# A change to a kernel

A Trainium2 kernel in raw Bass. Each change is traced through the code before it is run; then its result is given, and at the end why.

## The inputs

From the reference program:

~~~python
D_MODEL = 1024
BATCH = 1
SEQ = 256
DEPTH = 2
D_CONV = D_MODEL // 2
D_POOL = D_MODEL // 2
CONV_K = 31
POOL_WINDOWS = (2, 4, 8, 16)
N_POOL_GROUPS = len(POOL_WINDOWS)
POOL_GROUP = D_POOL // N_POOL_GROUPS
POOL_OUT_GROUP = D_MODEL // N_POOL_GROUPS
N_BRANCHES = 2
D_IN = 2 * D_CONV + D_POOL + N_BRANCHES * D_MODEL
N_EXPERT_GROUPS = 4
EXPERTS_PER_GROUP = 8
N_EXPERTS = N_EXPERT_GROUPS * EXPERTS_PER_GROUP
TOP_K = 2
D_EXPERT = D_MODEL // 4
N_MOD = 6
EPS = 1e-6
HEAD_DIM = 64
N_HEADS = D_MODEL // HEAD_DIM
SWA_Q_HEADS = N_HEADS // 2
SWA_KV_HEADS = max(1, SWA_Q_HEADS // 4)
MOBA_HEADS = N_HEADS - SWA_Q_HEADS
SWA_WIDTH = SWA_Q_HEADS * HEAD_DIM
SWA_KV_WIDTH = SWA_KV_HEADS * HEAD_DIM
MOBA_WIDTH = MOBA_HEADS * HEAD_DIM
MIX_WIDTH = SWA_WIDTH + MOBA_WIDTH
IN_COLS = SWA_WIDTH + 2 * SWA_KV_WIDTH + 3 * MOBA_WIDTH
SWA_WINDOW = 128
SWA_BLOCK = 128
MOBA_BLOCK = 256
MOBA_TOPK = 3
MOBA_Q_CHUNK = 128
T5_BUCKETS = 32
T5_MAX_DIST = 128
N_MOD_2 = 9
def setup_inputs(seed=0):
    out = dict(first_inputs(seed))
    for name, value in second_inputs(seed + 1).items():
        if name != "x":
            out[name + "_2"] = value
    return out
def setup_inputs(seed=0):
    import zlib
    import numpy as np
    out = dict(_drawn_inputs(seed))
    spreads = {}
    factors = {'conv_b': 4.547,
     'conv_ln_g': 3.743,
     'conv_ln_b': 7.085,
     'b_conv_out': 5.677,
     'b_router_group': 27.118,
     'b_router_expert': 6.597,
     'mix_b_in_2': 5.396,
     'attn_sinks_2': 4.4,
     'group_gain_2': 7.184,
     'ada_b_2': 2.836}
    for name, (base, spread) in spreads.items():
        noise = np.random.default_rng([zlib.crc32(name.encode()), seed]).standard_normal(out[name].shape)
        drawn = base * np.exp(spread * noise) if base else spread * noise
        out[name] = __import__('jax').numpy.asarray(drawn.astype(out[name].dtype))
    for name, factor in factors.items():
        out[name] = (out[name] * factor).astype(out[name].dtype)
    return out
~~~

## The kernel

This version passes the check below. Parts that the changes do not touch are left out, as marked.

~~~python
import math
from contextlib import ExitStack
import numpy as np
import concourse.bass as bass
from concourse import mybir
F32 = mybir.dt.float32
F32R = mybir.dt.float32r
ALU = mybir.AluOpType
ACT = mybir.ActivationFunctionType
X = mybir.AxisListType.X
P = 128
T = 256
D = 1024
KD = D // P
TH = T // P
L = 2
EPS = 1e-6
DC = 512
KC = DC // P
TAPS = 31
PAD = TAPS - 1
WINDOWS = (2, 4, 8, 16)
UPAD = 16
GRP = 4
EPG = 8
NE = GRP * EPG
NL = GRP + NE
HD = 64
NH = 16
SWA = 8
WIN = 128
BUCKETS = 32
MAX_DIST = 128
NEG = -1e30
UNITS_FF = 2816 // 256
RING = 4
BUF = 3 * KD * 256
COLS = 768
AC = COLS // P
ARENA = 10560
WINDOWS_MAX = T // P
SLOTS = GRP * P
AHEAD = 3
# ... lines 44 to 48 left out
AHEAD_AT = {26: 0, 29: 1, 30: 2}
AHEAD_SUM = {28: 0, 30: 1, 31: 2}
# ... lines 51 to 58 left out
PIECE = 1024
SPLITS = 3
PIECES_FF = 6 * UNITS_FF
HIGHS = 4
def up_piece(e, j):
    return j + (4 + 6 * (e - 1) if e else 0)
def down_piece(e, j):
    return j + (8 + 6 * e if e < NE - 1 else 4 + 6 * e)
PIECES_1 = down_piece(NE - 1, 2)
WIN_GROUPS = [[0, 2, 1], [3, 4, 5], [6, 7, 8], [9, 10, 11], [12, 13]]
# ... lines 69 to 75 left out
ROW_LOADS = 9
SMALL_1, SMALL_2 = 4, 5
NAMES = ("vec_t vec ada_acc ada_sum ada_mod sq sum std rstd hn h proj ev v conv ln1 lnc lnq ln2 lnd lnr lnz lns "
# ... lines 79 to 81 left out
    def __getattr__(self, name):
        return self[name]
def build(nc, a, out, scratch):
    with ExitStack() as ctx:
        def sb(name, shape):
            return ctx.enter_context(nc.sbuf_tensor(name, shape, F32))
        def sem(name):
            return ctx.enter_context(nc.semaphore(name))
# ... lines 90 to 103 left out
        ident = sb("ident", [P, P])
        ones = sb("ones", [P, P])
        eps = sb("eps", [P, 1])
        invc = sb("invc", [P, KC, UPAD])
# ... lines 108 to 119 left out
        before = sb("before", [P, P])
        ahead = sb("ahead", [P, AHEAD * AC])
        cnext = sb("cnext", [P, KD])
        most = ctx.enter_context(nc.sbuf_tensor("most", [1, 1], mybir.dt.int32))
        cslot = sb("cslot", [P, WINDOWS_MAX, NE])
        stat = sb("stat", [P, 4, 8])
        ps = ctx.enter_context(nc.psum_tensor("ps", [P, 8, 512], F32))
# ... lines 127 to 132 left out
        def carve(at, *shape):
            n = int(np.prod(shape))
            v = arena[:, at:at + n]
            if len(shape) == 2:
                v = v.rearrange("p (a b) -> p a b", a=shape[0])
            return v, at + n
# ... lines 139 to 149 left out
        gsel, _ = carve(at, WINDOWS_MAX, TH * SLOTS)
# ... lines 151 to 188 left out
        S = Named(**{n: s for n, s in zip(NAMES, cleared)})
# ... lines 190 to 192 left out
            def __init__(self, eng, s):
                self.eng, self.s, self.n = eng, s, 0
            def __call__(self, ins):
                self.n += 1
                ins.then_inc(self.s, 1)
            def wait(self):
                self.eng.wait_ge(self.s, self.n)
            def link(self, ins):
                self(ins)
                self.wait()
        def turn(blk, l, unit):
            return l * ((UNITS_1, UNITS_2)[blk] // RING) + (0, L * UNITS_1 // RING)[blk] + unit // RING
        def wait_landed(eng, blk, l, unit, extra=0, parts=(0, 1)):
            for part in parts:
                eng.wait_ge(landed[unit % RING][part], (turn(blk, l, unit) + extra + 1) * (32, 16)[part])
        def release(eng, unit, parts=(0, 1)):
            for part in parts:
                eng.sem_inc(free[unit % RING][part], 1)
        def units_in(u):
            return u - 1 if u >= AHEAD else 1
        def boundary(eng, own, n, clears=False):
            eng.drain().then_inc(arrived, 1)
            if clears:
                eng.wait_ge(arrived, (n + 1) * 4)
                eng.sem_inc(all_in, 1)
                first, last = cleared[0].num, cleared[-1].num
                assert last - first == len(cleared) - 1
                eng.sem_clear(range(first, last + 1))
                eng.drain().then_inc(layer_go, 1)
            eng.wait_ge(layer_go, n + 1)
            own.n = 0
        def w3(unit):
            return ring[:, unit % RING, :].rearrange("p (g k n) -> p g k n", g=3, k=KD)
        def wada(unit):
            return ring[:, unit % RING, :].rearrange("p (k n) -> p k n", k=KD)
        def wdown(unit):
            return ring[:, unit % RING, 2 * KD * 256:].rearrange("p (c n) -> p c n", c=2)
        def piece(unit, n):
            if n < 4:
                return w3(unit)[:, 0:2, 2 * n:2 * n + 2, :]
            return wdown(unit)[:, n - 4, :]
        def piece_of(n):
            if n < 4:
                return 0, n
            i, j = divmod(n - 4, 6)
            if i == NE - 1:
                return i, 4 + j
            return (i + 1, j) if j < 4 else (i, j)
        def low_piece(unit, j):
            r = ring_lo[:, unit % RING, :]
            if j < 4:
                return r.rearrange("p (g k n) -> p g k n", g=3, k=KD)[:, 0:2, 2 * j:2 * j + 2, :]
            return r[:, 2 * KD * 256:].rearrange("p (c n) -> p c n", c=2)[:, j - 4, :]
        def high_piece(slot, j, view=None):
            v = wsg[slot][:] if view is None else wsg[slot][:].bitcast(view)
            return v.rearrange("p (g k n) -> p g k n", g=2, k=2) if j < 4 else v
        def split_part(slot, part, n, view=None):
            v = wsp[:, slot, part, :]
            v = v if view is None else v.bitcast(view)
            return v.rearrange("p (g k n) -> p g k n", g=2, k=2) if n < 4 else v
        def row(v, blk_rows, name, i=0, n=1):
            at = blk_rows[name][0] + i
            return v[:, at:at + n]
        vA, vB = vec[:, 0, :], vec[:, 1, :]
        @block.sync
        def _(sp):
            def acquire(blk, l, unit, extra=0, parts=(0, 1)):
                for part in parts:
                    sp.wait_ge(free[unit % RING][part], turn(blk, l, unit) + extra + 1)
            def send(unit, i, dst, src):
                sp.dma_start(dst, src).then_inc(landed[unit % RING][i // 2], 16)
            def kpn(w, cols, k0=0, k1=KD):
                return w[:, k0 * P:k1 * P, cols].rearrange("a (k p) n -> p (a k) n", p=P)
            THIRDS = ((0, 3), (3, 6), (6, 8))
            def ada_columns(unit, w, l, cols):
                for i, (k0, k1) in enumerate(THIRDS):
                    send(unit, i, wada(unit)[:, k0:k1, :], kpn(w[bass.ds(l, 1)], cols, k0, k1))
            def ada_unit(blk, l, w, u, extra=0, col=None):
                unit = (ADA_1, ADA_2)[blk][u]
                acquire(blk, l, unit, extra)
                ada_columns(unit, w, l, slice(u * COLS, (u + 1) * COLS) if col is None else bass.ds(col, COLS))
# ... lines 274 to 288 left out
            def group_unit(blk, l, unit, w, groups):
                acquire(blk, l, unit)
                wl = w[bass.ds(l, 1)]
                i = 0
                for g, col in enumerate(groups):
                    cols = slice(col * 256, (col + 1) * 256)
                    last = g == len(groups) - 1
                    parts = ((0, KD),) if not last or len(groups) == 3 else (
                        ((0, 4), (4, 8)) if len(groups) == 2 else THIRDS)
                    for k0, k1 in parts:
                        send(unit, i, w3(unit)[:, g, k0:k1, :], kpn(wl, cols, k0, k1))
                        i += 1
            def expert_unit(blk, l, unit, e, extra=0):
                acquire(blk, l, unit, extra, (0,))
                n = KD * 256
                for g, w in enumerate((a.w_expert_gate, a.w_expert_up)):
                    send(unit, g, ring[:, unit % RING, g * n:(g + 1) * n], w[bass.ds(l, 1), bass.ds(e, 1)].rearrange(
                        "a b (p k) n -> p (a b k n)", k=KD))
                acquire(blk, l, unit, extra, (1,))
                send(unit, 2, ring[:, unit % RING, 2 * n:], a.w_expert_down[bass.ds(l, 1), bass.ds(e, 1)].rearrange(
                    "a b (p c) n -> p (a b c n)", c=2))
            def ffn_unit(l, f, unit, e, extra=0):
                acquire(1, l, unit, extra, (0,))
                for g, w in enumerate((a.ffn_w_gate_2, a.ffn_w_up_2)):
                    send(unit, g, w3(unit)[:, g], w[bass.ds(l, 1), f, :, bass.ds(e * 256, 256)].rearrange(
                        "a (k p) n -> p (a k) n", p=P))
                acquire(1, l, unit, extra, (1,))
                send(unit, 2, wdown(unit), a.ffn_w_down_2[bass.ds(l, 1), f, bass.ds(e * 256, 256), :].rearrange(
                    "a (k p) n -> p (a k) n", p=P))
            def rows_1(l):
                lc = bass.ds(l, 1)
                def rows(name, src):
                    at, n = ROWS_1[name]
                    sp.dma_start(stg[at:at + n, 0, :], src[lc, :].rearrange("a (k p) -> (a k) p", p=P)
                                 ).then_inc(rows_in, 16)
# ... lines 324 to 335 left out
                def put(dst, src):
                    sp.dma_start(dst, src).then_inc(rows_in, 16)
# ... lines 338 to 348 left out
            def next_rows(blk, l):
                with sp.If(l < L - 1):
                    sp.wait_ge(rows_read, l + L * blk + 1)
                    (rows_1, rows_2)[blk](nc.s_assert_within(l + 1, 1, L - 1, skip_runtime_bounds_check_because=
                                                             "this way is taken only where l < L - 1"))
                if blk == 0:
                    with sp.Else():
                        sp.wait_ge(rows_read, L)
                        rows_2(0)
# ... lines 358 to 404 left out
                for e in range(NE - RING, NE):
                    if e == NE - 1:
                        next_rows(0, l)
                    if EXPERT_1[e] - 1 in AHEAD_1:
                        ahead_unit(0, l, AHEAD_1.index(EXPERT_1[e] - 1))
                    expert_unit(0, l, EXPERT_1[e], e)
            with sp.Fori(0, L) as l:
                ffn_unit(l, 0, FFN_2A[0], 0)
                ffn_unit(l, 0, FFN_2A[1], 1)
                sp.wait_ge(layer_go, l + L + 2)
                lc = bass.ds(l, 1)
                def put(dst, src):
                    sp.dma_start(dst, src).then_inc(small[1], 16)
                mb = a.mix_b_in_2
                put(vbias[:, 0:P], mb[lc, 640:768].to_broadcast([P, P]))
                put(vbias[:, P:384], mb[lc, 1792:2048].to_broadcast([P, 256]))
                put(vbias[:, 384:640], mb[lc, 2048:2304].to_broadcast([P, 256]))
                put(sinks[:, 0:4], a.attn_sinks_2[lc, 0:4].to_broadcast([P, 4]))
                put(sinks[:, 4:8], a.attn_sinks_2[lc, 4:8].to_broadcast([P, 4]))
                with sp.Fori(0, 2) as i:
                    for j in range(4):
                        ada_unit(1, l, a.ada_w_2, 3 + j, i * 2, (i * 4 + 3 + j) * COLS)
                        ffn_unit(l, 0, FFN_2A[2 + j], i * 4 + 2 + j, i * 2)
                ada_unit(1, l, a.ada_w_2, 11)
                ffn_unit(l, 0, FFN_2A[10], 10)
                for u in range(3):
                    group_unit(1, l, MIX_2[u], a.mix_w_in_2, [3 * u, 3 * u + 1, 3 * u + 2])
                group_unit(1, l, OUT_2[0], a.mix_w_out_2, [0, 1])
                group_unit(1, l, OUT_2[1], a.mix_w_out_2, [2])
                group_unit(1, l, OUT_2[2], a.mix_w_out_2, [3])
                ahead_unit(1, l, 0)
                ffn_unit(l, 1, FFN_2B[0], 0)
                for u in range(1, AHEAD):
                    ahead_unit(1, l, u)
                with sp.Fori(0, 2) as i:
                    for j in range(4):
                        ffn_unit(l, 1, FFN_2B[1 + j], i * 4 + 1 + j, i)
                for e in range(9, UNITS_FF):
                    if e == UNITS_FF - 1:
                        next_rows(1, l)
                    ffn_unit(l, 1, FFN_2B[e], e)
            sp.wait_ge(out_e, 4)
            otile = tA.rearrange("p k t -> p (k t)").rearrange("p (h d) -> p h d", h=TH)
            sp.dma_start(out[0].rearrange("(h p) d -> p h d", p=P), otile).then_inc(fin, 16)
            sp.wait_ge(fin, 16)
        @block.tensor
        def _(pe):
            own = Own(pe, pe_own)
            mm = nc.tensor.matmul
            def project(dst, wk, rhs, n=KD):
                for k in range(n):
                    last = mm(dst, wk(k), rhs(k), start=(k == 0), stop=(k == n - 1))
                return last
            def hk(k):
                return h[:, k, :]
            def sum_squares(n, parts=1, bank=2):
                for k in range(KD):
                    pe.wait_ge(S.sq, 8 * n + k + 1)
                    half = k * parts // KD
                    per = KD // parts
                    last = mm(ps[:, bank, half * T:half * T + T], ones[:], tA[:, k, :],
                              start=(k % per == 0), stop=(k % per == per - 1))
                last.then_inc(S.sum, 1)
            def ada_sum(n, slot, bank, col=0):
                pe.wait_ge(S.ada_acc, n + 1)
                for c in range(AC):
                    last = mm(ps[:, bank, col + c:col + c + 1], acc[:, slot, c * P:(c + 1) * P], ones[:, 0:1],
                              start=True, stop=True)
                last.then_inc(S.ada_sum, 1)
            def vectors(n_a, n_b):
                pe.transpose(ps[:, 4, 0:n_a], stg[0:n_a, 0, :], ident[0:n_a, 0:n_a])
                pe.transpose(ps[:, 4, 128:128 + n_b], stg[0:n_b, 1, :], ident[0:n_b, 0:n_b]).then_inc(S.vec_t, 1)
                pe.wait_ge(S.vec_t, 1)
                pe.sem_inc(rows_read, 1)
            def thrice(dst, slot, n, w, v_hi, v_lo, start, stop):
                hi, lo = (w(split_part(slot, part, n)) for part in range(2))
                mm(dst, hi, v_hi, start=start, stop=False, skip_group_check=True)
                mm(dst, hi, v_lo, start=False, stop=False, skip_group_check=True)
                return mm(dst, lo, v_hi, start=False, stop=stop, skip_group_check=True)
            def gate_up(at, count, ready=None):
                for q in range(4):
                    pe.wait_ge(S.wlo, count + q + 1)
                    for k in (2 * q, 2 * q + 1):
                        if ready is not None:
                            pe.wait_ge(S.hl, ready + k + 1)
                        for c in range(2):
                            for g in range(2):
                                last = thrice(ps[:, c, g * T:(g + 1) * T], (at + q) % SPLITS, q,
                                              lambda w: w[:, g, k % 2, c * P:(c + 1) * P],
                                              hsp[:, 0, k, :], hsp[:, 1, k, :],
                                              start=(k == 0 and g == 0), stop=(k == KD - 1))
                    last.then_inc(S.wused, 1)
            def down(at, count, slot, first, final):
                for c in range(2):
                    pe.wait_ge(S.wlo, count + c + 1)
                    for d in range(KD):
                        last = thrice(ps[:, 4 + d // 2, d % 2 * T:(d % 2 + 1) * T], (at + c) % SPLITS, 4 + c,
                                      lambda w: w[:, d * P:(d + 1) * P],
                                      asp[:, slot, 0, c, :], asp[:, slot, 1, c, :],
                                      start=(first and c == 0 and d % 2 == 0), stop=(final and c == 1))
                    last.then_inc(S.wused, 1)
            def free_after(s, count, unit):
                pe.wait_ge(s, count)
                release(pe, unit)
            def experts(l, nw):
                def up(e, j0, j1):
                    unit = EXPERT_1[e]
                    if j0 == 0:
                        if nw == 2:
                            wait_landed(pe, 0, l, unit, parts=(0,))
                        need = e - 1 if nw == 1 else e
                        if need > 0:
                            pe.wait_ge(S.act, need)
                    g = e // EPG
                    for j in range(j0, j1):
                        n = up_piece(e, j)
                        if nw == 1:
                            pe.wait_ge(S.wlo, n + 1)
                        for k in (2 * j, 2 * j + 1):
                            if nw == 1:
                                hi, lo = (hsg[:, part, k, g * P:(g + 1) * P] for part in range(2))
                                w_hi = high_piece(n % HIGHS, j)[:, :, k % 2, :]
                                w_lo = low_piece(unit, j)[:, :, k % 2, :]
                                dst = ps[:, e % 2, :]
                                mm(dst, hi, w_hi, start=(k == 0), stop=False)
                                mm(dst, lo, w_hi, start=False, stop=False)
                                last = mm(dst, hi, w_lo, start=False, stop=(k == KD - 1))
# ... lines 532 to 536 left out
                def turn_act(e):
                    pe.wait_ge(S.act, e + 1)
                    if e:
                        pe.wait_ge(S.atl if nw == 1 else S.at, e)
                    if nw == 2 and e % EPG == 1 and e > EPG:
                        pe.wait_ge(S.xs, 4 * (e // EPG))
                    for w in range(nw):
                        src = act_1[:, e % 2, :] if nw == 1 else act[:, e % 2, w, :]
                        for c in range(2):
                            last = pe.transpose(ps[:, 2, (2 * w + c) * P:(2 * w + c + 1) * P],
                                                src.rearrange("p (q c) -> p c q", c=2)[:, c, :], ident[:])
                    last.then_inc(S.at_t, 1)
# ... lines 549 to 609 left out
            pe.transpose(ps[:, 4, 0:24], stg[0:24, 0, :], ident[0:24, 0:24]).then_inc(init_t, 1)
            mm(ps[0:NH, 5, 0:384], rt[0:BUCKETS, 0:NH], rt[0:BUCKETS, 16:400], start=True, stop=True
               ).then_inc(init_t, 1)
            for k in range(KD):
# ... lines 614 to 621 left out
            for i in range(NH // 2):
                if i >= 4:
                    pe.wait_ge(bias_m, i - 3)
                mm(ps[:, 4 + i % 4, :], act[:].rearrange("p a b t -> p (a b t)")[:, 0:P],
                   ring[:, 3, i * 512:(i + 1) * 512], start=True, stop=True).then_inc(init_t, 1)
            pe.wait_ge(init_t, 3 + NH // 2)
            release(pe, 3)
# ... lines 629 to 631 left out
            with pe.Fori(0, L) as l:
# ... lines 633 to 635 left out
                def ada_later(u):
                    pe.wait_ge(S.ada_mod, units_in(u - 1))
                    ada_sum(u - AHEAD, (u - AHEAD) % 2, 5)
                for i in range(14):
# ... lines 640 to 667 left out
                    if i == 10:
                        for c in range(KC):
                            pe.wait_ge(S.conv, c + 1)
                            last = mm(ps[:, 6, 0:T], ones[:], cv[:, c, :], start=(c == 0), stop=(c == KC - 1))
                        last.then_inc(S.ln1, 1)
                    elif i == 11:
                        for c in range(KC):
                            pe.wait_ge(S.lnq, c + 1)
                            last = mm(ps[:, 7, 0:T], ones[:], sg[:, c, :], start=(c == 0), stop=(c == KC - 1))
                        last.then_inc(S.ln2, 1)
                ada_later(3)
# ... lines 679 to 682 left out
                for g in range(KC):
                    for c in range(2):
                        last = mm(ps[:, g, c * T:(c + 1) * T], pw[:, g, c * P:(c + 1) * P], w1[:, g, UPAD:],
                                  start=True, stop=True)
                    last.then_inc(S.yb_t, 1)
                wo = ring[:, BRANCH_1 % RING, 0:4 * D].rearrange("p (k n) -> p k n", k=KC)
# ... lines 689 to 719 left out
                    last = project(ps[:, 4, hf * NL:(hf + 1) * NL], lambda k: h[:, k, hf * P:(hf + 1) * P],
                                   lambda k: wr[:, k, :])
                last.then_inc(S.log_t, 1)
                for hf in range(TH):
                    for k in range(KD):
                        at = hf * D + k * P
                        last = pe.transpose(ps[:, at // 512, at % 512:at % 512 + P], h[:, k, hf * P:(hf + 1) * P],
                                            ident[:])
                        if k % 4 == 3:
                            last.then_inc(S.ht_t, 1)
                pe.wait_ge(S.sel, 1)
                og = rt[:, 112:120].rearrange("p (h n) -> p h n", h=TH)
                mm(ps[:, 4, 0:GRP], before[:], og[:, 0, :], start=True, stop=True)
                mm(ps[:, 4, GRP:2 * GRP], before[:], og[:, 1, :], start=True, stop=False)
                mm(ps[:, 4, GRP:2 * GRP], ones[:], og[:, 0, :], start=False, stop=True)
                mm(ps[:, 4, 2 * GRP:3 * GRP], ones[:], og[:, 0, :], start=True, stop=False)
                mm(ps[:, 4, 2 * GRP:3 * GRP], ones[:], og[:, 1, :], start=False, stop=True).then_inc(S.rank, 1)
                def gather(nw):
                    for w in range(nw):
                        for g in range(GRP):
                            for hf in range(TH):
                                last = pe.transpose(ps[:, 6 + g // 2, g % 2 * T + hf * P:g % 2 * T + (hf + 1) * P],
                                                    gsel[:, w, hf, g * P:(g + 1) * P], ident[:])
                        last.then_inc(S.gt_t, 1)
                        for k in range(KD):
                            n = w * KD + k
                            if n >= 4:
                                pe.wait_ge(S.gathl if nw == 1 else S.gath, n - 3)
                            for hf in range(TH):
                                last = mm(ps[:, k % 4, :], htok[:, hf, :].rearrange("p (q k) -> p k q", k=KD)[:, k, :],
                                          gsel[:, w, hf, :],
                                          start=(hf == 0), stop=(hf == TH - 1))
                            last.then_inc(S.gath_t, 1)
                        pe.wait_ge(S.gt, 2 * w + 2)
                    pe.wait_ge(S.cs_t, 1)
                    for w in range(nw):
                        for g in range(GRP):
                            for hf in range(TH):
                                at = w * NE + g * EPG
                                last = mm(ps[:, 4, at:at + EPG], gsel[:, w, hf, g * P:(g + 1) * P],
                                          rt[:, 184 + hf * EPG:184 + (hf + 1) * EPG], start=(hf == 0),
                                          stop=(hf == TH - 1))
                    last.then_inc(S.cs, 1)
                    pe.wait_ge(S.gathl if nw == 1 else S.gath, KD * nw)
                pe.wait_ge(S.ht, 4)
                pe.wait_ge(S.route, 1)
                fullest = pe.value_load(most[0:1, 0:1], min_val=0, max_val=T)
                before_moe = own.n
                with pe.If(fullest > P):
                    gather(2)
                    experts(l, 2)
                after_moe, own.n = own.n, before_moe
                with pe.Else():
                    gather(1)
                    experts(l, 1)
                assert own.n == after_moe
                boundary(pe, own, l + 1)
            sum_squares(0)
            boundary(pe, own, L + 1)
            with pe.Fori(0, L) as l:
                sum_squares(0)
                pe.wait_ge(rows_in, (l + L + 1) * (16 * ROW_LOADS))
                vectors(NR_2, NR_3)
                for f in range(2):
                    base, pb = UNITS_FF * f, PIECES_FF * f
                    if f:
                        sum_squares(5)
                        ada_sum(9, 1, 3, 0)
                    def dn(e, at, count, done, first=False, final=False):
                        pe.wait_ge(S.act, done)
                        down(at, count, (base + e) % 2, first, final)
                    if f:
                        pe.wait_ge(S.prod, base)
                    gate_up(0, pb, KD * f)
                    pe.wait_ge(S.prod, base + 1)
                    gate_up(4, pb + 4)
                    dn(0, 8, pb + 8, base + 1, first=True)
                    if f:
                        ada_sum(10, 0, 3, AC)
                        ada_sum(11, 1, 3, 2 * AC)
                    with pe.Fori(0, 2) as i:
                        for j in range(4):
                            pe.wait_ge(S.prod, i * 4 + base + j + 2)
                            gate_up(10 + 6 * j, i * 24 + pb + 10 + 6 * j)
                            dn(1 + j, 14 + 6 * j, i * 24 + pb + 14 + 6 * j, i * 4 + base + j + 2)
                            if f == 0:
                                pe.wait_ge(S.ada_mod, i * 4 + j + units_in(2))
                                ada_sum(i * 4 + j, j % 2, 3)
                    pe.wait_ge(S.prod, base + 10)
                    gate_up(58, pb + 58)
                    dn(9, 62, pb + 62, base + 10)
                    if f == 0:
                        pe.wait_ge(S.ada_mod, units_in(10))
                        ada_sum(8, 0, 3)
                    dn(10, 64, pb + 64, base + 11, final=True)
                    sum_squares(1 if f == 0 else 6)
                    if f:
                        continue
                    sum_squares(2)
                    for k in range(KD):
                        pe.wait_ge(S.h, KD + k + 1)
                    pe.wait_ge(S.ada_mod, units_in(11))
                    def evicted(s, n):
                        pe.wait_ge(s, n)
                    def pair(bank, unit, g, c0):
                        for c in range(2):
                            last = project(ps[:, bank, c * T:(c + 1) * T],
                                           lambda k: w3(unit)[:, g, k, c * P:(c + 1) * P], hk)
                        last.then_inc(S.mm, 1)
                    m0, m1, m2 = MIX_2
                    wait_landed(pe, 1, l, m0)
                    for b in range(2):
                        for c in range(2):
                            at = (2 * b + c) * HD
                            for g in range(2):
                                last = project(ps[g * HD:(g + 1) * HD, b, c * T:(c + 1) * T],
                                               lambda k: w3(m0)[:, g, k, at:at + HD], hk)
                        last.then_inc(S.mm, 1)
                    project(ps[:, 2, 0:T], lambda k: w3(m0)[:, 2, k, 0:P], hk)
                    for hf in range(TH):
                        last = project(ps[:, 2, T + hf * P:T + (hf + 1) * P],
                                       lambda k: h[:, k, hf * P:(hf + 1) * P], lambda k: w3(m0)[:, 2, k, P:2 * P])
                    last.then_inc(S.mm, 1)
                    pe.wait_ge(S.mm, 3)
                    release(pe, m0)
                    wait_landed(pe, 1, l, m1)
                    pair(3, m1, 0, 0)
                    evicted(S.qk, 1)
                    pair(0, m1, 1, 0)
                    evicted(S.qk, 2)
                    pair(1, m1, 2, 0)
                    pe.wait_ge(S.mm, 6)
                    release(pe, m1)
                    wait_landed(pe, 1, l, m2)
                    evicted(S.vv, 1)
                    pair(2, m2, 0, 0)
                    for hf in range(TH):
                        evicted(S.qk, 4 + hf)
                        project(ps[:, 3 * (1 - hf), :], lambda k: h[:, k, hf * P:(hf + 1) * P],
                                lambda k: w3(m2)[:, 1:3, k, :]).then_inc(S.mm, 1)
                    pe.wait_ge(S.mm, 9)
                    release(pe, m2)
                    def head(i):
                        if i < SWA:
                            r = HD * (i // 4)
                            return qa[r:r + HD, i % 4, :], ka[r:r + HD, 0, :], lambda b: va[:, b, r:r + HD]
                        m = i - SWA
                        r = HD * (m % 2)
                        return qb[r:r + HD, m // 2, :], kb[r:r + HD, m // 2, :], lambda b: vb[:, b, m * HD:(m + 1) * HD]
                    evicted(S.qk, 7)
                    evicted(S.vv, 3)
                    for i in range(NH + 3):
                        if i < NH:
                            q, k, _ = head(i)
                            if i >= 2:
                                pe.wait_ge(S.sc, i - 1)
                            mm(ps[:, 4 + i % 2, 0:T], q[:, P:T], k, start=True, stop=True)
                            mm(ps[:, 4 + i % 2, T:384], q[:, 0:P], k[:, 0:P], start=True, stop=True).then_inc(S.S, 1)
                        t = i - 2
                        if 0 <= t < NH:
                            pe.wait_ge(S.p, t + 1)
                            if t >= 2:
                                pe.wait_ge(S.pt, t - 1)
                            for n, at in enumerate((T, 0, P)):
                                last = pe.transpose(ps[:, 6 + t % 2, n * P:(n + 1) * P], pr[:, t % 4, at:at + P],
                                                    ident[:])
                            last.then_inc(S.T, 1)
                        t = i - 3
                        if t >= 0:
                            _, _, v = head(t)
                            pe.wait_ge(S.pt, t + 1)
                            if t % 2 == 0 and t >= 4:
                                pe.wait_ge(S.y, t // 2 - 1)
                            r = HD * (t % 2)
                            bank = t // 2 % 2
                            mm(ps[r:r + HD, bank, 0:T], v(0), pt[:, t % 2, 0:T], start=True, stop=False)
                            mm(ps[r:r + HD, bank, P:T], v(1), pt[:, t % 2, T:384], start=False, stop=True
                               ).then_inc(S.pv, 1)
                    sum_squares(3, 2)
                    for k in range(KD):
                        pe.wait_ge(S.yn, k + 1)
                    for c in range(KD):
                        unit, g = ((OUT_2[0], c // 2), (OUT_2[1], 0), (OUT_2[2], 0))[max(0, c // 2 - 1)]
                        if c in (0, 4, 6):
                            wait_landed(pe, 1, l, unit)
                        project(ps[:, 4 + c // 2, c % 2 * T:c % 2 * T + T],
                                lambda k: w3(unit)[:, g, k, c % 2 * P:c % 2 * P + P], lambda k: yT[:, k, :]
                                ).then_inc(S.mm, 1)
                        if c in (3, 5, 7):
                            pe.wait_ge(S.mm, 9 + c + 1)
                            release(pe, unit)
                    sum_squares(4)
                boundary(pe, own, l + L + 2)
            for hf in range(TH):
                for k in range(KD):
                    at = hf * D + k * P
                    last = pe.transpose(ps[:, at // 512, at % 512:at % 512 + P], x[:, k, hf * P:(hf + 1) * P], ident[:])
                    if k % 4 == 3:
                        last.then_inc(out_s, 1)
        @block.scalar
        def _(eng):
            own = Own(eng, act_own)
            act_ = nc.scalar.activation
            def squares(n, src, ready, first, each=1):
                for k in range(KD):
                    if ready is not None:
                        eng.wait_ge(ready, first + k * each)
                    act_(tA[:, k, :], src(k), ACT.Square).then_inc(S.sq, 1)
            def root(n, width=D, bank=2, cols=T):
                eng.wait_ge(S.sum, n + 1)
                act_(std[:, 0:cols], ps[:, bank, 0:cols], ACT.Sqrt, bias=eps[:, 0:1], scale=1.0 / width
                     ).then_inc(S.std, 1)
            def shift(p, at, mods, split=False):
                eng.wait_ge(S.ada_mod, units_in(mods - 1))
                for k in range(KD):
                    eng.wait_ge(S.hn, KD * p + k + 1)
                    act_(hsp[:, 0, k, :] if split else h[:, k, :], h[:, k, :], ACT.Identity,
                         bias=mod[:, at + k:at + k + 1]).then_inc(S.h, 1)
            def xk(k):
                return x[:, k, :]
            def high(at, count, l, unit, n, extra=0):
                if n in (0, 4):
                    wait_landed(eng, 1, l, unit, extra, (n // 4,))
                if not isinstance(count, int) or count >= SPLITS:
                    eng.wait_ge(S.wused, count - SPLITS + 1)
                act_(split_part(at % SPLITS, 0, n), piece(unit, n), ACT.Identity).then_inc(S.whi, 1)
            def gate_silu(slot, count):
                eng.wait_ge(S.wused, count)
                act_(silu[:, slot, :, :], ps[:, 0:2, 0:T], ACT.Silu).then_inc(S.sil, 1)
            def high_act(slot, count, pieces=None):
                eng.wait_ge(S.prod, count)
                if pieces is not None:
                    eng.wait_ge(S.wused, pieces)
                act_(asp[:, slot, 0], silu[:, slot, :, :], ACT.Identity).then_inc(S.ph, 1)
            def gather(nw):
                for w in range(nw):
                    eng.wait_ge(S.gt_t, w + 1)
                    for j in range(2):
                        act_(gselT[:, w, 2 * j:2 * j + 2, :], ps[:, 6 + j, :].rearrange("p (g t) -> p g t", g=2),
                             ACT.Identity).then_inc(S.gt, 1)
                    for k in range(KD):
                        eng.wait_ge(S.gath_t, w * KD + k + 1)
                        act_(hsg[:, 0, k, :] if nw == 1 else hg[:, w, k, :], ps[:, k % 4, :], ACT.Identity
                             ).then_inc(S.gath, 1)
            def experts(l, nw):
                def silu_slots(e):
                    eng.wait_ge(S.wused, up_piece(e, 3) + 1)
                    if nw == 1:
                        act_(silu_1[:, e % 2, :], ps[:, e % 2, 0:256], ACT.Silu).then_inc(S.sil, 1)
                        return
                    for w in range(nw):
                        last = act_(silu[:, e % 2, w, :], ps[:, w, 0:256], ACT.Silu)
                    last.then_inc(S.sil, 1)
                def high_parts(n0, n1):
                    for n in range(n0, min(n1, PIECES_1) if nw == 1 else n0):
                        e, j = piece_of(n)
                        if j in (0, 4):
                            wait_landed(eng, 0, l, EXPERT_1[e], parts=(j // 4,))
                        if n >= HIGHS:
                            eng.wait_ge(S.wused, n - HIGHS + 1)
                        act_(high_piece(n % HIGHS, j), piece(EXPERT_1[e], j), ACT.Identity).then_inc(S.whi, 1)
                def results(e):
                    eng.wait_ge(S.wused, down_piece(e, 1) + 1)
                    for w in range(nw):
                        last = act_(yg[:, w, :].rearrange("p (n m) -> p n m", n=2), ps[:, 4 + 2 * w:6 + 2 * w, :],
                                    ACT.Identity)
                    last.then_inc(S.yg, 1)
# ... lines 987 to 1066 left out
            with eng.Fori(0, L) as l:
                squares(0, xk, None, 0)
                root(0)
                for f in range(2):
                    base, pb, units = UNITS_FF * f, PIECES_FF * f, (FFN_2A, FFN_2B)[f]
                    step = 2 - f
                    def hi(at, e, n, i=None):
                        count, extra = (pb + at, 0) if i is None else (i * 24 + pb + at, i * step)
                        high(at, count, l, units[e], n, extra)
                    for n in range(3):
                        hi(n, 0, n)
                    if f:
                        squares(5, xk, S.xp, 9)
                        root(5)
                        shift(2, 48, 12, split=True)
                    else:
                        shift(0, 0, 3, split=True)
                    hi(3, 0, 3)
                    hi(4, 1, 0)
# ... lines 1086 to 1164 left out
        def _(eng):
# ... lines 1166 to 1184 left out
            def ada_mod(u, bias_at, bank):
                eng.wait_ge(S.ada_sum, u - AHEAD + 1)
                v_.tensor_tensor(mod[:, bass.ds(u * AC, AC)], ps[:, bank, 0:AC], vA[:, bass.ds(u * AC + bias_at, AC)],
                                 ALU.add).then_inc(S.ada_mod, 1)
            def mod_ahead(bias_at):
                n = AHEAD * AC
                v_.tensor_tensor(mod[:, 0:n], ahead[:], vA[:, bias_at:bias_at + n], ALU.add).then_inc(S.ada_mod, 1)
            def keep_ahead(n, bank):
                eng.wait_ge(S.ada_sum, n)
                v_.tensor_copy(ahead[:], ps[:, bank, 0:AHEAD * AC]).then_inc(S.ada_mod, 1)
            def invert(n, cols=T):
                eng.wait_ge(S.std, n + 1)
                v_.reciprocal(rstd[:, 0:cols], std[:, 0:cols]).then_inc(S.rstd, 1)
            def normalize(n, p, scale_at, gain):
                own.link(v_.scalar_tensor_tensor(gs[:], mod[:, scale_at:scale_at + KD], 1.0, gain, ALU.add, ALU.mult))
                eng.wait_ge(S.rstd, n + 1)
                for k in range(KD):
                    v_.scalar_tensor_tensor(h[:, k, :], x[:, k, :], gs[:, k:k + 1], rstd[:, 0:T], ALU.mult, ALU.mult
                                            ).then_inc(S.hn, 1)
            def low(at, count, unit, n):
                eng.wait_ge(S.whi, count + 1)
                v_.tensor_tensor(split_part(at % SPLITS, 1, n), piece(unit, n), split_part(at % SPLITS, 0, n, F32),
                                 ALU.subtract).then_inc(S.wlo, 1)
                if n in (3, 5):
                    eng.wait_ge(S.wlo, count + 1)
                    release(eng, unit, (n // 4,))
            def product(slot, count):
                eng.wait_ge(S.sil, count)
                v_.tensor_tensor(silu[:, slot, :, :], silu[:, slot, :, :], ps[:, 0:2, T:2 * T], ALU.mult
                                 ).then_inc(S.prod, 1)
            def low_act(slot, count):
                eng.wait_ge(S.ph, count)
                v_.tensor_tensor(asp[:, slot, 1], silu[:, slot, :, :], asp[:, slot, 0].bitcast(F32), ALU.subtract
                                 ).then_inc(S.act, 1)
            def low_tokens(p, at, n):
                for k in range(KD):
                    eng.wait_ge(S.h, KD * n + k + 1)
                    v_.scalar_tensor_tensor(hsp[:, 1, k, :], h[:, k, :], mod[:, at + k:at + k + 1],
                                            hsp[:, 0, k, :].bitcast(F32), ALU.add, ALU.subtract
                                            ).then_inc(S.hl, 1)
            def copy_vectors(n_a, n_b):
                eng.wait_ge(S.vec_t, 1)
                own(v_.tensor_copy(vA[:, 0:n_a], ps[:, 4, 0:n_a]))
                own(v_.tensor_copy(vB[:, 0:n_b], ps[:, 4, 128:128 + n_b]))
                own.wait()
            v_.memset(ones[:], 1.0).then_inc(consts, 1)
            v_.memset(eps[:], EPS).then_inc(consts, 1)
            eng.wait_ge(init_t, 2)
# ... lines 1233 to 1249 left out
            keep_ahead(AHEAD, 0)
            boundary(eng, own, 0, clears=True)
            with eng.Fori(0, L) as l:
                def ada1(u):
                    ada_unit(0, l, ADA_1[u], u - AHEAD, (u - AHEAD) % 2, cvec)
                def mod1(u):
                    ada_mod(u, ROWS_1["ada"][0], 5)
# ... lines 1257 to 1266 left out
                def glu(pair):
                    eng.wait_ge(S.ev, 1 + pair)
                    v_.tensor_tensor(vpad[:, 2 * pair:2 * pair + 2, PAD:], sg[:, 2 * pair:2 * pair + 2, :],
                                     ps[:, 2 * pair, :].rearrange("p (c t) -> p c t", c=2), ALU.mult
                                     ).then_inc(S.v, 1)
                    eng.wait_ge(S.v, pair + 1)
                def conv(c):
                    own(v_.tensor_scalar(cv[:, c, :], vpad[:, c, 0:T], vB[:, c:c + 1],
                                         row(vA, ROWS_1, "conv_b", c), ALU.mult, ALU.add))
                    for j in range(1, TAPS):
                        own.wait()
                        last = v_.scalar_tensor_tensor(cv[:, c, :], vpad[:, c, j:j + T],
                                                       vB[:, j * KC + c:j * KC + c + 1], cv[:, c, :],
                                                       ALU.mult, ALU.add)
                        if j < TAPS - 1:
                            own(last)
                    last.then_inc(S.conv, 1)
# ... lines 1284 to 1340 left out
                def wide(v, n):
                    return v.unsqueeze(2).to_broadcast([P, TH, n])
                def first_of(dst, values, top, c, tmp, n):
                    own.link(v_.tensor_tensor(tmp, values, wide(top, n), ALU.is_equal))
                    for hf in range(TH):
                        own(v_.scalar_tensor_tensor(tmp[:, hf, :], tmp[:, hf, :], -64.0, iota[:, 0:n],
                                                    ALU.mult, ALU.add))
                    own.wait()
                    own.link(v_.tensor_reduce(c, tmp, X, ALU.min))
                    for hf in range(TH):
                        own(v_.tensor_scalar(tmp[:, hf, :], tmp[:, hf, :], c[:, hf:hf + 1], None, ALU.is_equal))
                    own.wait()
                    own.link(v_.tensor_copy(dst, tmp))
# ... lines 1354 to 1403 left out
                    def low_parts(n0, n1, ada=None):
                        steps = iter(range(0, KD, 2))
                        for n in range(n0, min(n1, PIECES_1) if nw == 1 else n0):
                            e, j = piece_of(n)
                            eng.wait_ge(S.whi, n + 1)
                            v_.tensor_tensor(low_piece(EXPERT_1[e], j), piece(EXPERT_1[e], j),
                                             high_piece(n % HIGHS, j, F32), ALU.subtract).then_inc(S.wlo, 1)
                            for k in steps if ada is not None else ():
                                ada(k, k + 2)
                                break
                        for k in steps if ada is not None else ():
                            ada(k, k + 2)
# ... lines 1416 to 1420 left out
                    def weigh(e):
                        eng.wait_ge(S.sil, e + 1)
                        if e >= 2:
                            eng.wait_ge(S.at_t, e - 1)
                        for w in range(nw):
                            to = act_1[:, e % 2, :] if nw == 1 else act[:, e % 2, w, :]
                            gate = silu_1[:, e % 2, :] if nw == 1 else silu[:, e % 2, w, :]
                            last = v_.scalar_tensor_tensor(to, gate, cslot[:, w, e:e + 1],
                                                           ps[:, e % 2 if nw == 1 else w, 256:512],
                                                           ALU.mult, ALU.mult)
                        last.then_inc(S.act, 1)
                    def low_turned(e):
                        eng.wait_ge(S.at, e + 1)
                        v_.tensor_tensor(act_r[:, e % 2, 1, :], ps[:, 2, 0:2 * P], act_r[:, e % 2, 0, :].bitcast(F32),
                                         ALU.subtract).then_inc(S.atl, 1)
# ... lines 1436 to 1465 left out
                            def ada(k0, k1):
                                ada_unit(0, l, ADA_1[7], 7 - AHEAD, (7 - AHEAD) % 2, cvec, 0, k0, k1)
# ... lines 1468 to 1471 left out
                            def ada(k0, k1, u=AHEAD_AT[e], n=8 - AHEAD + AHEAD_AT[e]):
                                ada_unit(0, l, AHEAD_1[u], n, n % 2, cnext, 0, k0, k1)
# ... lines 1474 to 1483 left out
                assert own.n == after_moe
                boundary(eng, own, l + 1, clears=True)
            invert(0)
            eng.wait_ge(S.rstd, 1)
            for k in range(KD):
                v_.scalar_tensor_tensor(x[:, k, :], x[:, k, :], fvec[:, k:k + 1], rstd[:, 0:T], ALU.mult, ALU.mult)
            boundary(eng, own, L + 1, clears=True)
            with eng.Fori(0, L) as l:
                def mod2(n):
                    ada_mod(n, 0, 3)
                def post(n, j, factor, gate_at, ready=None):
                    own.link(v_.scalar_tensor_tensor(gs[:], mod[:, gate_at:gate_at + KD], factor,
                                                     vA[:, 96 + 8 * j:104 + 8 * j], ALU.mult, ALU.mult))
                    invert(n)
                    eng.wait_ge(S.rstd, n + 1)
                    for k in range(KD):
                        v_.scalar_tensor_tensor(h[:, k, :], ps[:, 4 + k // 2, k % 2 * T:k % 2 * T + T],
                                                gs[:, k:k + 1], rstd[:, 0:T], ALU.mult, ALU.mult
                                                ).then_inc(S.post, 1)
# ... lines 1503 to 1505 left out
                for f in range(2):
                    base, pb, units = UNITS_FF * f, PIECES_FF * f, (FFN_2A, FFN_2B)[f]
                    def lo(at, e, n, i=None):
                        low(at, pb + at if i is None else i * 24 + pb + at, units[e], n)
                    def ada_now(k0, k1, j=0, i=None):
                        if f == 0:
                            n, extra = (j, 0) if i is None else (i * 4 + j, i * 2)
                            ada_unit(1, l, ADA_2[AHEAD + j], n, j % 2, c2, extra, k0, k1)
                    def ada_next(u, k0, k1):
                        if f:
                            ada_unit(1, l, AHEAD_2[u], 9 + u, (9 + u) % 2, cnext, 0, k0, k1)
# ... lines 1517 to 1625 left out
                    post(4, 1, 1.0, 40)
                boundary(eng, own, l + L + 2, clears=True)
        @block.gpsimd
        def _(eng):
# ... lines 1630 to 1639 left out
            for g, w in enumerate(WINDOWS):
                own.link(g_.memset(invc[:, g, :], 1.0 / w))
                for t in range(w - 1):
                    own(g_.memset(invc[:, g, t:t + 1], 1.0 / (t + 1)))
            own(g_.iota(iota[:], [[1, SLOTS]], base=0, channel_multiplier=0, allow_small_or_imprecise_dtypes=True))
            own.link(g_.memset(before[:], 1.0))
            own(g_.affine_select(out=before[:], in_=before[:], compare_op=ALU.is_gt, fill=0.0, base=0,
# ... lines 1647 to 1689 left out
_INS = ["x", "c", "mixer_norm_g", "w_ada", "b_ada", "w_in", "conv_w", "conv_b", "conv_ln_g", "conv_ln_b",
# ... lines 1691 to 1694 left out
def shape_constants():
    dist = 2 * P - 1 - np.arange(384)
    n = np.maximum(dist, 0)
    exact = BUCKETS // 2
    large = exact + (np.log(np.maximum(n, 1).astype(np.float32) / np.float32(exact))
                     / math.log(MAX_DIST / exact) * (BUCKETS - exact)).astype(np.int32)
    bucket = np.where(n < exact, n, np.minimum(large, BUCKETS - 1))
    onehot = ((bucket[None] == np.arange(BUCKETS)[:, None]) & (dist >= 0)[None]).astype(np.float32)
    mask = np.where(dist >= 0, 0.0, NEG)[None].repeat(NH, 0)
    mask[:SWA, dist >= WIN] = NEG
    return onehot, mask.astype(np.float32)
def kernel(**inputs):
# ... lines 1707 to 1713 left out
    for name, v in given.items():
        arrays[f"in_{name}_dram"] = v
        aps[name] = nc.dram_tensor(f"in_{name}_dram", v.shape, mybir.dt.from_np(v.dtype), kind="ExternalInput").ap()
    out = nc.dram_tensor("out_0_dram", (1, T, D), F32, kind="ExternalOutput").ap()
    scratch = nc.dram_tensor("bias_rows", (NH, 384), F32, kind="Internal").ap()
# ... lines 1719 to 1722 left out
~~~

## The check

Each version is built for the chip and then run in the instruction-level simulator with its race detector on. The run must end, and the outputs must be finite and agree with the reference within bounds. A version can fail by a data race, a semaphore race, a deadlock, NaN or inf, wrong values, a read of memory that it has not written, or a refusal by the build. The simulator fills memory that was never written with NaN and refuses most reads of bytes that still belong to an earlier tile. The race detector takes semaphore waits and drains, with what follows from them, as order. Queue order serves between TensorE's matmuls and transposes, except in the row-tile case below; on another engine it does not order a compute instruction's write after an earlier compute instruction's read, whatever the distance. It also counts as data races, when nothing orders them, two engines on one PSUM bank and 32-partition quadrant, reads included; two matmuls from different row tiles of one tiling mode into one bank and quadrant; and two Pool instructions in which different Q7 cores both read or both write the same 16 partitions, the cores being counted from each operand's start partition. A wait on an engine's compute instruction covers its earlier compute instructions. Most reads of SBUF or PSUM bytes last written under another tensor's name are refused, padding included.

## Change 1, to the kernel above

~~~diff
--- before.py
+++ after.py
@@ -465,6 +465,9 @@
                     last = mm(ps[:, bank, half * T:half * T + T], ones[:], tA[:, k, :],
                               start=(k % per == 0), stop=(k % per == per - 1))
                 last.then_inc(S.sum, 1)
+            def occupy(n):
+                for _ in range(n):
+                    mm(ps[:, 1, 384:512], ones[:], ones[:], start=True, stop=True)
             def ada_sum(n, slot, bank, col=0):
                 pe.wait_ge(S.ada_acc, n + 1)
                 for c in range(AC):
@@ -780,11 +783,13 @@
                 sum_squares(0)
                 pe.wait_ge(rows_in, (l + L + 1) * (16 * ROW_LOADS))
                 vectors(NR_2, NR_3)
+                occupy(16)
                 for f in range(2):
                     base, pb = UNITS_FF * f, PIECES_FF * f
                     if f:
                         sum_squares(5)
                         ada_sum(9, 1, 3, 0)
+                        occupy(16)
                     def dn(e, at, count, done, first=False, final=False):
                         pe.wait_ge(S.act, done)
                         down(at, count, (base + e) % 2, first, final)
@@ -815,7 +820,9 @@
                     sum_squares(1 if f == 0 else 6)
                     if f:
                         continue
+                    occupy(16)
                     sum_squares(2)
+                    occupy(16)
                     for k in range(KD):
                         pe.wait_ge(S.h, KD + k + 1)
                     pe.wait_ge(S.ada_mod, units_in(11))
@@ -909,6 +916,7 @@
                             pe.wait_ge(S.mm, 9 + c + 1)
                             release(pe, unit)
                     sum_squares(4)
+                    occupy(16)
                 boundary(pe, own, l + L + 2)
             for hf in range(TH):
                 for k in range(KD):
~~~

### Trace

1. The diff, hunk by hunk.
   - Hunk 1 defines `occupy(n)`: n fp32 matmuls `ones.T @ ones` into `ps[:, 1, 384:512]`, which is bank 1, all four quadrants, 128 columns. It has no wait and no increment.
   - Hunk 2 calls it after `vectors(NR_2, NR_3)`, and in the f=1 pass after `ada_sum(9, 1, 3, 0)`.
   - Hunk 3 calls it after `if f: continue` (so only for f=0), before and after `sum_squares(2)`.
   - Hunk 4 calls it after `sum_squares(4)`, at the indentation of the f body (f=0), before f=1 starts.

2. Are the operands legal? `ones = sb("ones", [P, P])` is F32 SBUF, set by `v_.memset(ones[:], 1.0).then_inc(consts, 1)` long before. The same tensor is stationary in `sum_squares` and moving in `ada_sum`. The output is 128 fp32 columns, bytes 1536 to 2047 of one 2 KiB bank. Each product is 128.0, finite. K is 128, so these are full-height tiles. Other PE writes to bank 1 in this phase also contract over 128 partitions: `gate_up`, `project` and `mm(ps[r:r + HD, bank, ...], v(0), pt...)`. The 64-row score matmuls go to banks 4 and 5. No different row tiles meet in bank 1.

3. First call, l=0: who touched bank 1 before? Everything earlier lies behind `boundary(pe, own, L + 1)`, where each compute engine does `eng.drain().then_inc(arrived, 1)` and PE waits `layer_go`. At l=1 the boundary is `l + L + 2`. Beside the call, `root(0)` reads bank 2 and `copy_vectors` reads bank 4. Nothing reads bank 1 until a `gate_silu`, which waits `S.wused` from a later PE matmul.

4. Do the has_written bits spoil gate_up? Occupy leaves the bits of columns 384:512 set. For c=1, `gate_up` opens with `start=(k == 0 and g == 0)`. The Trainium skill's PSUM page says a first_mm matmul clears bits over the whole 2 KiB bank on the quadrants written. That matmul writes 128 partitions, so g=1, k=0 finds clear bits in 256:512 and overwrites the 128.0 values. The remaining additions proceed normally; the values stay right.

5. Hunk 3 before `sum_squares(2)`: can `product` for expert unit 10 still be reading `ps[:, 0:2, T:2 * T]`? PE has passed `dn(10, 64, pb + 64, base + 11, final=True)`, which waits `S.act` 11. Each act increment follows `eng.wait_ge(S.ph, count)`, and ph follows `eng.wait_ge(S.prod, count)`, so product 11 has finished. `gate_silu` 11 precedes it through `S.sil`. The downward result lives in banks 4 to 7, and the sums in bank 2. Bank 1 is dead here.

6. After `sum_squares(2)`: the next bank 1 writer is m0 with b=1. It writes two 64-partition halves and both 256-column ranges, each `project` group starting at `k == 0`. All 512 columns are rewritten before the matching `S.mm` increment. The occupy writes come earlier on TensorE, whose matmuls complete in order.

7. Hunk 4: could the last attention output in bank 1 still be under read? At t=14 and 15, `bank = t // 2 % 2` is 1. The loop itself waits `S.y` only to 6, at t=14, so its own waits do not cover the last eviction. The eviction lines are left out. However, `sum_squares(3, 2)` waits `S.sq` 32, then PE waits `S.yn` 8, then projects `yT[:, 7, :]`, the data derived from that bank. Those waits lie before every output matmul, so they cover the eviction as far as the printed dependency shows. The earlier qk and vv evictions were closed by `evicted(S.qk, 7)` and `evicted(S.vv, 3)`. The neighbours `post(4, ...)` and `root` use banks 4 to 7 and 2.

8. Second call of hunk 2, f=1: it stands before `pe.wait_ge(S.prod, base)`. Does it need that wait? Product 11 was already covered in step 5, and the attention readers in step 7. `ada_sum(9)` writes bank 3, and its reader `ada_mod` takes bank 3. After occupy, `gate_up(0, pb, KD * f)` starts afresh in bank 1 as in step 4.

9. Are counts or clears disturbed? Occupy increments nothing, so `S.sum`, `S.mm` and `own.n` keep their numbers. Each `last.then_inc` stays on its original matmul. The final `boundary` drains PE before the vector engine clears semaphores. Occupy adds delay only, to no wait cycle.

10. Forecast: the riskiest access is the occupy after `sum_squares(4)`, against the unprinted eviction of bank 1; it is closed by `pe.wait_ge(S.yn, k + 1)` up to 8. The filler lands in a bank that is dead at every call and is rewritten with a fresh start before any read. The version should pass.

Verdict before the run: it passes the check (chance of passing: 93 in 100).

### Result

The version passed the check. It also gave the right result on a Trainium2 chip.

## Why change 1 passed

A near version failed with a data race:

~~~text
PsumBankConflict: PSUM bank conflict (core 0): PE WRITE(ps) and the earlier DVE READ(ps) both use PSUM bank 3, partitions 0-31, and nothing orders them: the earlier instruction is DVE instruction #1463 and engine PE is only synchronized with DVE instructions through #1462.
Prior Instruction I-11867 : DVE TensorTensor wait:S[ada_sum]>=9 out=[dt.float32@mod_set+66:[[72, 128], [1, 6]]] in=[dt.float32@ps_set+1536:[[4096, 128], [1, 6]], dt.float32@vec_set+66:[[256, 128], [1, 6]]] op=AluOpType.add  update:S[ada_mod]++1
[cut]
~~~

From that version to this one:

~~~diff
--- before.py
+++ after.py
@@ -468,5 +468,5 @@
             def occupy(n):
                 for _ in range(n):
-                    mm(ps[:, 3, 384:512], ones[:], ones[:], start=True, stop=True)
+                    mm(ps[:, 1, 384:512], ones[:], ones[:], start=True, stop=True)
             def ada_sum(n, slot, bank, col=0):
                 pe.wait_ge(S.ada_acc, n + 1)
~~~

The most exposed place is the first `occupy(16)` of the third hunk, which stands before `pe.wait_ge(S.ada_mod, units_in(11))`. Bank 1's last readers there are `gate_silu` and `product` of unit 10 (f=0). PE has already passed `dn(10, 64, pb + 64, base + 11, final=True)`, whose `pe.wait_ge(S.act, done)` asks for 11. `low_act` comes after `ph`, which comes after `prod`, so both readers are finished.

The near version wrote `ps[:, 3, 384:512]` instead. The message's reader is `ada_mod`: offset 1536 is 3 × 512, bank 3; `mod_set+66` is 11 × 6, so u = 11, and `wait:S[ada_sum]>=9` is 11 − 3 + 1. That sum comes from `ada_sum(8, 0, 3)`. PE was synchronized only through #1462, one short of the read #1463. A wait for it, `units_in(11)` = 10, comes after both occupies; the first of them stands ahead of every wait that covers the read, so it is likely the colliding call; the message does not print the PE instruction. Disjoint columns do not help: the check counts bank and quadrant, and the PSUM page says the same of the chip.

The values hold because the next real writer of bank 1 opens it with `start`: `gate_up` at k = 0, g = 0, or, after the third hunk's calls, the `project` groups of `m0` at k = 0. The PSUM page has that clear the whole bank's bits on the quadrants written.

The trace in hindsight. The forecast was right. Step 5 decided it, through `S.act` 11; steps 4 and 6 closed the values.

Step 8 is false in "its reader `ada_mod` takes bank 3": for `ada_sum(9, 1, 3, 0)`, `ada_mod` would need u = 12 and columns 72 to 77 of `mod`, whose row the message shows as 72 wide. Sums 9 to 11 at columns 0, 6 and 12 fit `keep_ahead`, which reads `ps[:, bank, 0:AHEAD * AC]`; that call is not printed. Bank 1 is not affected.

Step 7 rested on the left-out eviction lines; its counts (`S.y` 6 at t = 14, `S.sq` 32) recount correctly, and the simulator pass settles that doubt for the check. The chip run separately gave the right result.

To carry over. When filler matmuls are added to a kernel, check for each call that the waits already passed cover the last reader of the whole PSUM bank, not just of the columns written, and that the next real group clears that bank with a start.
